# A change to a kernel

A Trainium2 kernel in Tile for eight cores. Each change is traced through the code before it is run; then its result is given, and at the end why.

## The inputs

From the reference program:

~~~python
D_MODEL = 1024
BATCH = 1
SEQ = 1024
DEPTH = 1
PLE_DIM = 256
GRID_W = 64
H_DIFF = 4
DH_DIFF = 64
DV_DIFF = 2 * DH_DIFF
H_NA = 8
DH_NA = 64
WIN_R = 8
WIN_C = 16
N_BUCKETS = 32
MAX_DIST = 128
Q_BLOCK = 128
W_A = H_DIFF * DV_DIFF
W_B = H_NA * DH_NA
D_MIX = W_A + W_B
SPLITS = (
    2 * H_DIFF * DH_DIFF,
    2 * H_DIFF * DH_DIFF,
    W_A,
    W_A,
    W_B,
    W_B,
    W_B,
    W_B,
)
D_IN = sum(SPLITS)
EPS = 1e-6
NEG = -1e30
kernel_name = "hybrid_diffattn_natten_encoder_layer"
_first_inputs = setup_float32
_narrow_inputs = setup_float32
~~~

The reference program's inputs, by name, type and shape, before any split over the cores:

~~~text
x: bfloat16 [1, 1024, 1024]
p: bfloat16 [1, 1, 1024, 256]
norm_g: bfloat16 [1, 1024]
w_in: bfloat16 [1, 1024, 4096]
w_out: bfloat16 [1, 1024, 1024]
q_norm_a: bfloat16 [1, 64]
k_norm_a: bfloat16 [1, 64]
lam_q1: bfloat16 [1, 64]
lam_k1: bfloat16 [1, 64]
lam_q2: bfloat16 [1, 64]
lam_k2: bfloat16 [1, 64]
subln_g: bfloat16 [1, 128]
t5_bias: bfloat16 [32, 4]
q_norm_b: bfloat16 [1, 64]
k_norm_b: bfloat16 [1, 64]
na_rpb: bfloat16 [1, 8, 15, 31]
w_ple_gate: bfloat16 [1, 1024, 1024]
w_ple_proj: bfloat16 [1, 256, 1024]
~~~

## The kernel

This version passes the check below. Parts that the changes do not touch are left out, as marked.

~~~python
import ml_dtypes
import numpy as np
import concourse.bass as bass
import concourse.tile as tile
from concourse import mybir
from concourse.libnrt import PhysicalAddress, get_dma_mask_from_physical, logical_to_physical_core_id
from contextlib import ExitStack
F32 = mybir.dt.float32
BF16 = mybir.dt.bfloat16
F16 = mybir.dt.float16
ACT = mybir.ActivationFunctionType
ALU = mybir.AluOpType
GROUPS = [list(range(8))]
# ... lines 14 to 24 left out
        "p": (None, None, ("core_a", "core_b", "hbm"), None),
        "t5_bias": (None, ("core_a", "core_b")),
        "na_rpb": (None, ("core_a", "core_b", "hbm"), None, None),
    }
def _onehot():
    m = np.zeros((32, 2048), np.float32)
    rel = np.arange(2048) - 1024
    rel[0] = -1023
    bucket = np.zeros(2048, np.int64)
    for start, b in BUCKET_STARTS:
        bucket[rel >= start] = b
    m[bucket, np.arange(2048)] = 1.0
    return m
def _na_masks():
    col = np.zeros((128, 2, 40), np.float32)
    row = np.zeros((128, 12), np.float32)
    for ri in range(4):
        for ci in range(32):
            q = ri * 32 + ci
            for half, base in ((0, max(ci - 8, 0)), (1, min(ci, 24))):
                for cj in range(40):
                    if not base <= cj < base + 16:
                        col[q, half, cj] = NEG
            for j in range(12):
                if not 0 <= j - ri < 8:
                    row[q, j] = NEG
    return np.concatenate([col.reshape(128, 80), row], axis=1)
def kernel(tc, ins, outs):
    nc = tc.nc
    out = outs[0]
    x = ins["x"][0]
    w_in = ins["w_in"][0]
    w_out = ins["w_out"][0]
    w_gate = ins["w_ple_gate"][0]
    w_proj = ins["w_ple_proj"][0]
    p_in = ins["p"][0, 0]
    onehot_d = nc.inline_tensor(_onehot().astype(ml_dtypes.bfloat16), name="onehot")
    blk = np.kron(np.eye(2), np.ones((64, 64))).astype(np.float32)
    cst_d = nc.inline_tensor(np.concatenate([np.eye(128), blk, _na_masks()], axis=1).astype(ml_dtypes.bfloat16), name="cst_d")
    pid = nc.partition_id()
    head = pid // 2
    half = pid % 2
    LW = 1984
    l_dram = nc.dram_tensor("l_line", (128, LW), BF16)
    rpb_dram = nc.dram_tensor("rpb_line", (32, 560), BF16)
    with ExitStack() as es:
        cst = es.enter_context(tc.sbuf_pool(name="cst", bufs=1))
        wk = es.enter_context(tc.sbuf_pool(name="wk", bufs=2))
        ps = es.enter_context(tc.psum_pool(name="ps", bufs=2))
        nc.scalar.preload_act_table_set("natural_log_exp_and_others")
        def bank(shape, dt=F32, name="b"):
            return ps.tile(shape, dt, tag="b", bufs=4, name=name)
        def pair(shape, dt=F32, name="a"):
            return ps.tile(shape, dt, tag="a", bufs=2, name=name)
        wv = w_in.rearrange("(c p) n -> p c n", p=128)
        xr = cst.tile([128, 1024], BF16, name="xr")
        nc.sync.dma_start(out=xr[:], in_=x[:, :])
        grow = cst.tile([128, 1024], BF16, name="grow")
        nc.scalar.dma_start(out=grow[:], in_=ins["norm_g"][0:1, :].to_broadcast([128, 1024]))
        consts = cst.tile([128, 348], BF16, name="consts")
        nc.scalar.dma_start(out=consts[:], in_=cst_d[:, :])
        zrow = cst.tile([32, 64], BF16, name="zrow")
        nc.gpsimd.memset(zrow[:], 0.0)
        nc.gpsimd.dma_start(out=rpb_dram[:, 0:32], in_=zrow[:, 0:32])
        nc.gpsimd.dma_start(out=rpb_dram[:, 497:560], in_=zrow[:, 0:63])
        nc.gpsimd.dma_start(out=rpb_dram[:, 32:497], in_=ins["na_rpb"][0].rearrange("h a b -> h (a b)").to_broadcast([32, 465]))
        po = cst.tile([128, 256], BF16, name="po")
        nc.sync.dma_start(out=po[:], in_=p_in[:, :])
        wos = cst.tile([128, 1024], BF16, name="wos")
        wB = cst.tile([128, 8, 256], BF16, name="wB")
        wA = cst.tile([128, 8, 512], BF16, name="wA")
# ... lines 96 to 104 stand in the diff
        nc.gpsimd.dma_start(out=t5_t[:], in_=ins["t5_bias"][:, :])
        gvec = cst.tile([128, 4], BF16, name="gvec")
        for t, nm, lo in ((2, "q_norm_b", 0), (2, "k_norm_b", 64), (1, "k_norm_a", 0), (1, "k_norm_a", 64),
                          (0, "q_norm_a", 0), (0, "q_norm_a", 64)):
            nc.gpsimd.dma_start(out=gvec[lo:lo + 64, t:t + 1], in_=ins[nm][0].rearrange("(p o) -> p o", o=1))
        t4 = cst.tile([128, 12, 48], BF16, name="t4")
        for ri in range(4):
# ... lines 112 to 126 stand in the diff
        eps_t = cst.tile([128, 1], F32, name="eps_t")
        nc.vector.memset(eps_t[:], EPS)
        epss_t = cst.tile([128, 1], F32, name="epss_t")
        nc.vector.memset(epss_t[:], EPS * 2.0 ** -80)
        sh_t = cst.tile([128, 1], F32, name="sh_t")
        nc.vector.memset(sh_t[:], float(-40 * np.log(2.0)))
        one_t = cst.tile([128, 1], F32, name="one_t")
        nc.vector.memset(one_t[:], 1.0)
        zero_t = cst.tile([128, 1], F32, name="zero_t")
        nc.vector.memset(zero_t[:], 0.0)
        ones_b = cst.tile([128, 640], BF16, name="ones_b")
        nc.vector.memset(ones_b[:], 1.0)
        qb = cst.tile([128, 1024], F16, name="qb")
        kb = cst.tile([128, 1024], F16, name="kb")
        ka = cst.tile([128, 1024], F16, name="ka")
        q1 = cst.tile([128, 512], F16, name="q1")
        q2 = cst.tile([128, 512], F16, name="q2")
        nc.vector.memset(qb[64:128, :], 0.0)
        nc.vector.memset(kb[64:128, :], 0.0)
        nc.vector.memset(q1[64:128, :], 0.0)
        nc.vector.memset(q2[0:64, :], 0.0)
        prn = [[cst.tile([128, 360 if t in (0, 3) else 480], BF16, name="prn%d%d" % (t, c)) for c in range(2)] for t in range(4)]
        for c in range(2):
            nc.gpsimd.memset(prn[0][c][:, 320:360], 0.0)
# ... lines 151 to 157 stand in the diff
        xTa, xTb = xTab[:, 0], xTab[:, 1]
        rstd = cst.tile([128, 1], F32, name="rstd")
        sqx = wk.tile([128, 1024], BF16, tag="prd0", name="sqx")
        nc.scalar.activation(sqx[:], xr[:], ACT.Square, bias=zero_t[:], accum_out=rstd[:])
        xg = wk.tile([128, 1024], F32, tag="nsd", name="xg")
        nc.vector.tensor_tensor(xg[:], xr[:], grow[:], ALU.mult)
        nc.scalar.activation(rstd[:], rstd[:], ACT.Ln, bias=eps_t[:], scale=1.0 / 1024)
        nc.scalar.activation(rstd[:], rstd[:], ACT.Exp, bias=zero_t[:], scale=-0.5)
        xs = [cst.tile([128, 512], F16, name="xs%d" % h) for h in range(2)]
        xn = [cst.tile([128, 4, 128], F16, name="xn%d" % h) for h in range(2)]
        nc.vector.tensor_scalar(xs[0][:], xg[:, 0:512], rstd[:, 0:1], None, ALU.mult)
        nc.scalar.activation(xs[1][:], xg[:, 512:1024], ACT.Copy, scale=rstd[:, 0:1])
        for h in range(2):
            pt = bank([128, 4, 128], F16, name="pt")
            for c in range(4):
                nc.tensor.transpose(pt[:, c, :], xs[h][:, 128 * c:128 * (c + 1)], identh[:])
            if h:
                nc.scalar.copy(xn[h][:], pt[:])
            else:
                nc.vector.tensor_copy(xn[h][:], pt[:])
        with tc.collective(replica_groups=GROUPS, shared_outs=[xTa, xTb], sems=2) as cc:
            ia = cc.remote_dma_broadcast_einops(xTa.rearrange("p r c t -> p r (c t)"), xn[0][:].rearrange("p c t -> p (c t)"), remote_sem=cc.sems[0], repeat="R p f -> S p R f")
# ... lines 180 to 185 stand in the diff
        for j in range(4):
            lps = bank([128, 512], name="lps")
            nc.tensor.matmul(lps[:], lhsT=t5_b[:], rhs=onehot_b[:, 512 * j:512 * (j + 1)], start=True, stop=True)
            if j % 2:
                nc.scalar.copy(lrow[:, 512 * j:512 * (j + 1)], lps[:])
            else:
                nc.vector.tensor_copy(lrow[:, 512 * j:512 * (j + 1)], lps[:])
        woT = cst.tile([128, 8, 128], BF16, name="woT")
        xrT = cst.tile([128, 8, 128], BF16, name="xrT")
        pT = cst.tile([128, 2, 128], BF16, name="pT")
        def transposed(dst, src, n):
            tp = bank([128, n, 128], BF16, name="tp")
            for c in range(n):
                nc.tensor.transpose(tp[:, c, :], src[:, 128 * c:128 * (c + 1)], ident)
# ... lines 200 to 214 stand in the diff
        nc.sync.dma_start(out=wp[:], in_=w_proj.rearrange("(c p) n -> p c n", p=128))
        wo = cst.tile([128, 8, 1024], BF16, name="wo")
        nc.sync.dma_start(out=wo[:], in_=w_out.rearrange("(c p) n -> p c n", p=128))
        bias_na = cst.tile([128, 2, 2, 12, 40], BF16, name="bias_na")
        for c in range(2):
            o = 8 if c == 0 else 0
            nc.vector.tensor_tensor(bias_na[:, c, 0], t4[:, :, o:o + 40],
                                    masks[:, 40 * c:40 * c + 40].unsqueeze(1).to_broadcast([128, 12, 40]), ALU.add)
            nc.vector.tensor_tensor(bias_na[:, c, 1], bias_na[:, c, 0],
                                    masks[:, 80:92].unsqueeze(2).to_broadcast([128, 12, 40]), ALU.add)
        gs = cst.tile([128, 4], F32, name="gs")
        nc.vector.tensor_scalar(gs[:, 0:1], gvec[:, 0:1], 0.125, None, ALU.mult)
        nc.vector.tensor_copy(gs[:, 1:2], gvec[:, 1:2])
        nc.vector.tensor_scalar(gs[0:64, 2:3], gvec[0:64, 2:3], 0.125, None, ALU.mult)
# ... lines 229 to 235 stand in the diff
            t, cc_ = xTc(c)
            return t[:, 4 * sh:4 * sh + 4, cc_, :]
        def xown(c):
            t, cc_ = xTc(c)
            return t[:, :, cc_, bass.ds(half * 64, 64)]
        def acc(pp, w, col, rhs_of, cs):
            for c in cs:
                nc.tensor.matmul(pp, lhsT=w[:, c, col:col + 128], rhs=rhs_of(c), start=(c == 0), stop=(c == 7))
        vz = cst.tile([128, 1024], BF16, name="vz")
        zbs = cst.tile([64, 1024], BF16, name="zbs")
        va = cst.tile([128, 8, 128], BF16, name="va")
        zas = cst.tile([128, 512], F32, name="zas")
        vbn = cst.tile([128, 8, 2, 64], BF16, name="vbn")
        vst = cst.tile([64, 8, 2, 120], BF16, name="vst")
        vg = vz[0:64].rearrange("d (r c) -> d r c", c=64)
        CH = (0, 3, 6, 9, 4, 7, 10, 13)
        pq = [bank([128, 512], name="pq") for _ in range(2)]
        pv_ = [bank([128, 512], name="pv_") for _ in range(2)]
        HI, LO = range(0, 4), range(4, 8)
        for sh in range(2):
            acc(pq[sh][:], wB, 0, lambda c: xhalf(c, sh), HI)
        for sh in range(2):
            acc(pv_[sh][:], wB, 128, lambda c: xhalf(c, sh), HI)
        spb = pair([128, 2, 512], name="spb")
        sqs = [wk.tile([128, 512], BF16, tag="sqn", name="sqn") for _ in range(2)]
        for sh in range(2):
            acc(pq[sh][:], wB, 0, lambda c: xhalf(c, sh), LO)
            nc.scalar.activation(sqs[sh][:], pq[sh][:], ACT.Square, bias=zero_t[:])
        for sh in range(2):
            acc(pv_[sh][:], wB, 128, lambda c: xhalf(c, sh), LO)
            nc.tensor.matmul(spb[:, sh, :], lhsT=blk_b, rhs=sqs[sh][:], start=True, stop=True)
        nc.vector.tensor_copy(vz[:, 0:512], pv_[0][:])
        def rsqrt(src, scale=1.0 / 64):
            rs = wk.tile([128, 512], F32, tag="rsn", name="rsn")
            nc.scalar.activation(rs[:], src, ACT.Ln, bias=eps_t[:], scale=scale)
            nc.scalar.activation(rs[:], rs[:], ACT.Exp, bias=zero_t[:], scale=-0.5)
            return rs
        def scaled(dst, pp, gv, rs, lo, hi, f=lambda a: a):
            nc.vector.scalar_tensor_tensor(dst, f(pp[lo:hi]), gv[lo:hi], f(rs[lo:hi]), ALU.mult, ALU.mult)
        for sh in range(2):
            rs = rsqrt(spb[:, sh, :])
            for c in range(2):
                dst = qb[0:64].rearrange("d (t c r w) -> d t c r w", t=4, c=2, r=4)[:, 2 * sh:2 * sh + 2, c]
                scaled(dst, pq[sh], gqb8, rs, 0, 64, lambda a: a.rearrange("d (t r c w) -> d t r c w", t=2, c=2, r=4)[:, :, :, c])
            scaled(kb[0:64, 512 * sh:512 * (sh + 1)], pq[sh], gqb8, rs, 64, 128)
        nc.scalar.copy(vz[:, 512:1024], pv_[1][:])
        for k, r in enumerate(CH):
            for c in range(2):
                nc.gpsimd.tensor_copy(vst[:, k, c].rearrange("d (r c) -> d r c", c=40), vg[:, r:r + 3, 24 * c:24 * c + 40])
        yb = cst.tile([64, 1024], BF16, name="yb")
        kg = kb[:].rearrange("d (r c) -> d r c", c=64)
        ROWS = ((0, 8, 4, 0, (0, 1, 2), 0), (0, 11, 0, 1, (0, 1, 2, 3), 0),
                (4, 15, 0, 1, (4, 5, 6, 7), 0), (8, 16, 0, 0, (5, 6, 7), 40))
        N = [{} for _ in range(4)]
        def na_scores(t):
            lo, hi, jr, kind, chunks, lead = ROWS[t]
            nk = (hi - lo) * 40
            sp = pair([128, 2, 512], name="sna")
            N[t]["sp"] = sp
            for c in range(2):
                nc.tensor.matmul(sp[:, c, 0:nk].rearrange("q (r c) -> q r c", c=40),
                                 lhsT=qb[:, 256 * t + 128 * c:256 * t + 128 * c + 128],
                                 rhs=kg[:, lo:hi, 24 * c:24 * c + 40], start=True, stop=True)
        def na_soft(t):
            lo, hi, jr, kind, chunks, lead = ROWS[t]
            nr = hi - lo
            nk = nr * 40
            l = wk.tile([128, 2], F32, tag="lna", name="lna")
            for c in range(2):
                ns = wk.tile([128, 440], F32, tag="nsna", name="nsna")
                mx = wk.tile([128, 1], F32, tag="mxna", name="mxna")
                nc.vector.tensor_tensor_reduce(out=ns[:, 0:nk], in0=N[t]["sp"][:, c, 0:nk],
                                               in1=bias_na[:, c, kind, jr:jr + nr, :].rearrange("q r c -> q (r c)"),
                                               scale=-1.0, scalar=3e38, op0=ALU.add, op1=ALU.min, accum_out=mx[:])
                nc.scalar.activation(prn[t][c][:, lead:lead + nk], ns[:, 0:nk], ACT.Exp, bias=mx[:], scale=-1.0, accum_out=l[:, c:c + 1])
            N[t]["l"] = l
        def na_diag(t):
            rl = wk.tile([128, 2], F32, tag="rlna", name="rlna")
            nc.vector.reciprocal(rl[:], N[t]["l"][:])
            dg = wk.tile([128, 2, 128], BF16, tag="dgna", name="dgna")
            for c in range(2):
                nc.vector.tensor_scalar(dg[:, c, :], ident, rl[:, c:c + 1], None, ALU.mult)
            N[t]["dg"] = dg
        def na_flip(t):
            nch = len(ROWS[t][4])
            pts = wk.tile([128, 2, 4, 128], BF16, tag="ptsna", name="ptsna")
            for c in range(2):
                ptp = bank([128, 4, 128], name="ptna")
                for j in range(nch):
                    nc.tensor.matmul(ptp[0:120, j, :], lhsT=prn[t][c][:, 120 * j:120 * j + 120], rhs=N[t]["dg"][:, c, :], start=True, stop=True)
                if c:
                    nc.scalar.copy(pts[0:120, c, 0:nch, :], ptp[0:120, 0:nch, :])
                else:
                    nc.vector.tensor_copy(pts[0:120, c, 0:nch, :], ptp[0:120, 0:nch, :])
            N[t]["pts"] = pts
        def na_av(t):
            chunks = ROWS[t][4]
            op = bank([64, 2, 128], name="ona")
            for c in range(2):
                for j, k in enumerate(chunks):
                    nc.tensor.matmul(op[:, c, :], lhsT=vbn[0:120, k, c, :], rhs=N[t]["pts"][0:120, c, j, :], start=(j == 0), stop=(j == len(chunks) - 1))
            for c in range(2):
                yv = yb[:].rearrange("d (r c) -> d r c", c=64)[:, 4 * t:4 * t + 4, 32 * c:32 * c + 32]
                zv = zbs[:].rearrange("d (r c) -> d r c", c=64)[:, 4 * t:4 * t + 4, 32 * c:32 * c + 32]
                nc.vector.tensor_tensor(yv, op[:, c].rearrange("d (r c) -> d r c", c=32), zv, ALU.mult)
        def b_values(g):
            pvt = bank([128, 4, 2, 64], BF16, name="pvt")
            for j in range(4):
                for c in range(2):
                    nc.tensor.transpose(pvt[0:120, j, c, :], vst[:, 4 * g + j, c], ident[0:64, 0:64])
            nc.vector.tensor_copy(vbn[0:120, 4 * g:4 * g + 4], pvt[0:120])
        def silu(dst, src, lo, hi, n, dt):
            zc = wk.tile([128, n], dt, tag="zc", name="zc")
            nc.vector.tensor_scalar(zc[lo:hi], src, -60.0, None, ALU.max)
            e = wk.tile([128, n], F32, tag="nsd", name="se")
            nc.scalar.activation(e[lo:hi], zc[lo:hi], ACT.Exp, bias=zero_t[lo:hi], scale=-1.0)
# ... lines 352 to 452 stand in the diff
            d["pr"].append(pr)
        def d_diag(i):
            d = D[i]
            rl = wk.tile([128, 2], F32, tag="rld", name="rld")
            nc.vector.reciprocal(rl[:], d["l"][:])
            d["dg"] = []
            for m in range(2):
                dg = wk.tile([128, 128], BF16, tag="dgd%d" % m, name="dgd")
                if m:
                    nc.vector.tensor_scalar(dg[:], ident, rl[:, m:m + 1], neglam[:, 0:1], ALU.mult, ALU.mult)
                else:
                    nc.vector.tensor_scalar(dg[:], ident, rl[:, m:m + 1], None, ALU.mult)
                d["dg"].append(dg)
# ... lines 466 to 496 stand in the diff
        wogs = cst.tile([128, 1024], BF16, name="wogs")
        wog = cst.tile([128, 8, 1024], BF16, tag="xT", name="wog")
        SL = (slice(0, 512), slice(512, 1024))
        def side_wog(n):
            pw = bank([128, 512], name="pw")
            for c in range(8):
                nc.tensor.matmul(pw[:], lhsT=woT[:, c, :], rhs=wg[:, c, SL[n]], start=(c == 0), stop=(c == 7))
            if n:
# ... lines 505 to 535 stand in the diff
            for c in range(8):
                nc.tensor.matmul(pg[:, n, :], lhsT=xrT[:, c, :], rhs=wg[:, c, SL[n]], start=(c == 0), stop=False)
        for n in range(2):
            nc.tensor.matmul(pout[:, n, :], lhsT=ident, rhs=xr[:, SL[n]], start=True, stop=False)
            for h in range(4):
                nc.tensor.matmul(pout[:, n, :], lhsT=rbc[:, h, :], rhs=wo[:, 4 + h, SL[n]], start=False, stop=False)
            for h in range(4):
                nc.tensor.matmul(pg[:, n, :], lhsT=rbc[:, h, :], rhs=wog[:, 4 + h, SL[n]], start=False, stop=False)
        ra = cst.tile([128, 8, 64], BF16, name="ra")
        with tc.collective(replica_groups=GROUPS, shared_outs=[ra[:]], sems=1) as cc:
            i1 = cc.remote_dma_broadcast_einops(ra[:], ya[:].rearrange("p (s f) -> p s f", s=8), remote_sem=cc.sems[0], rearrange="R p S f -> S p R f")
            cc.wait_inc(cc.sems[0], i1, acquire=[ra[:]])
        every_t = cst.tile([128, 2, 8, 512], BF16, tag="wg", name="every")
        every = [every_t[:, n] for n in range(2)]
        ots = [cst.tile([128, 512], BF16, name="ot%d" % n) for n in range(2)]
        for n in range(2):
            for h in range(4):
                nc.tensor.matmul(pg[:, n, :], lhsT=ra[:, 2 * h:2 * h + 2, :], rhs=wog[:, h, SL[n]], start=False, stop=(h == 3))
            for h in range(4):
                nc.tensor.matmul(pout[:, n, :], lhsT=ra[:, 2 * h:2 * h + 2, :], rhs=wo[:, h, SL[n]], start=False, stop=(h == 3))
            e = wk.tile([128, 512], F32, tag="rsn", name="e")
            nc.scalar.activation(e[:], pg[:, n, :], ACT.Sigmoid, bias=zero_t[:])
            nc.vector.tensor_tensor(e[:], e[:], pj[n][:], ALU.mult)
            nc.vector.tensor_tensor(ots[n][:], e[:], pout[:, n, :], ALU.add)
        ov = out[0].rearrange("(r p) f -> p r f", r=8)
        with tc.collective(replica_groups=GROUPS, shared_outs=[every[0], every[1]], sems=2) as cc:
            for arm in tc.SwitchCoreId([mybir.EngineType.Pool, mybir.EngineType.SP], n=128):
                rank = arm.logical % 8
                src = arm.pa.phys
                dst = logical_to_physical_core_id(arm.logical - rank)
                pa = PhysicalAddress.from_phys(dst)
                mask = get_dma_mask_from_physical(src, dst)
                for n in range(2):
                    cc.remote_dma(every[n][:, rank, :], ots[n][:], remote_sem=cc.sems[n], pid=pa.pnc, routing_id=pa.rid, dma_engine_mask=mask)
                if rank == 0:
                    total = sum(bin(get_dma_mask_from_physical(logical_to_physical_core_id(arm.logical + r), src)).count("1") for r in range(8))
                    for n in range(2):
                        cc.wait_inc(cc.sems[n], total, acquire=[every[n]])
                    for n in range(2):
                        nc.sync.dma_start(out=ov[:, :, SL[n]], in_=every[n])
~~~

## The check

Each version is built for the chip and then run in the instruction-level simulator with its race detector on. The run must end, and the outputs must be finite and agree with the reference within bounds. A version can fail by a data race, a semaphore race, a deadlock, NaN or inf, wrong values, a read of memory that it has not written, or a refusal by the build. The simulator fills memory that was never written with NaN and refuses most reads of bytes that still belong to an earlier tile. Tile gives a tile its slot at its first write; tiles of one tag take their slots in the order in which the code first writes them, while other ready work may be reordered; a deadlock over slots is found when the kernel is built.

## Change 1, to the kernel above

~~~diff
--- before.py
+++ after.py
@@ -96,9 +96,6 @@
         for dst, src in ((0, 2048), (64, 2560), (128, 3072), (192, 3584)):
             nc.sync.dma_start(out=wB[:, :, dst:dst + 64], in_=wv[:, :, bass.ds(pid * 64 + src, 64)])
         KA, VA, QA, ZA = 0, 128, 256, 384
-        def load_wA(dst, src):
-            nc.sync.dma_start(out=wA[:, :, dst:dst + 128], in_=wv[:, :, bass.ds(head * 128 + src, 128)])
-        nc.sync.dma_start(out=wos[:], in_=w_out[bass.ds(pid * 128, 128), :])
         onehot_b = cst.tile([32, 2048], BF16, name="onehot_b")
         nc.gpsimd.dma_start(out=onehot_b[:], in_=onehot_d[:, :])
         t5_t = cst.tile([32, 1], BF16, name="t5_t")
@@ -112,15 +109,6 @@
             off = 32 + (3 - ri) * 31 + 15 - 8
             rb = rpb_dram[0:1, off:off + 1]
             nc.sync.dma_start(out=t4[32 * ri:32 * ri + 32], in_=bass.AP(rb.tensor, rb.offset, [[559, 32], [31, 12], [1, 48]]))
-        load_wA(KA, 512)
-        load_wA(VA, 1024)
-        load_wA(QA, 0)
-        load_wA(ZA, 1536)
-        gsub = cst.tile([128, 1], BF16, name="gsub")
-        nc.sync.dma_start(out=gsub[:], in_=ins["subln_g"][0].rearrange("(p o) -> p o", o=1))
-        lam_in = cst.tile([128, 4, 64], BF16, name="lam_in")
-        for j, nm in enumerate(("lam_q1", "lam_k1", "lam_q2", "lam_k2")):
-            nc.sync.dma_start(out=lam_in[:, j, :], in_=ins[nm][0:1, :].to_broadcast([128, 64]))
         ident = consts[:, 0:128]
         blk_b = consts[:, 128:256]
         masks = consts[:, 256:348]
@@ -151,7 +139,7 @@
             nc.gpsimd.memset(prn[1][c][:, 440:480], 0.0)
             nc.gpsimd.memset(prn[2][c][:, 440:480], 0.0)
             nc.gpsimd.memset(prn[3][c][:, 0:40], 0.0)
-        es.enter_context(tc.manual_schedule(engines={mybir.EngineType.PE, mybir.EngineType.Activation, mybir.EngineType.DVE}))
+        es.enter_context(tc.manual_schedule(engines={mybir.EngineType.PE, mybir.EngineType.Activation, mybir.EngineType.DVE, mybir.EngineType.Pool}))
         identh = cst.tile([128, 128], F16, name="identh")
         nc.vector.tensor_copy(identh[:], ident)
         xTab = cst.tile([128, 2, 8, 4, 128], F16, tag="xT", name="xTab")
@@ -180,6 +168,13 @@
             ib = cc.remote_dma_broadcast_einops(xTb.rearrange("p r c t -> p r (c t)"), xn[1][:].rearrange("p c t -> p (c t)"), remote_sem=cc.sems[1], repeat="R p f -> S p R f")
             cc.wait_inc(cc.sems[0], ia, acquire=[xTa])
             cc.wait_inc(cc.sems[1], ib, acquire=[xTb])
+        for dst, src in ((KA, 512), (QA, 0), (VA, 1024), (ZA, 1536)):
+            nc.gpsimd.dma_start(out=wA[:, :, dst:dst + 128], in_=wv[:, :, bass.ds(head * 128 + src, 128)])
+        gsub = cst.tile([128, 1], BF16, name="gsub")
+        nc.gpsimd.dma_start(out=gsub[:], in_=ins["subln_g"][0].rearrange("(p o) -> p o", o=1))
+        lam_in = cst.tile([128, 4, 64], BF16, name="lam_in")
+        for j, nm in enumerate(("lam_q1", "lam_k1", "lam_q2", "lam_k2")):
+            nc.gpsimd.dma_start(out=lam_in[:, j, :], in_=ins[nm][0:1, :].to_broadcast([128, 64]))
         t5_b = cst.tile([32, 128], BF16, name="t5_b")
         nc.vector.tensor_copy(t5_b[:], t5_t[:].to_broadcast([32, 128]))
         lrow = cst.tile([128, 2048], BF16, tag="lrow", name="lrow")
@@ -200,15 +195,15 @@
             nc.vector.tensor_copy(dst[:], tp[:])
         transposed(xrT, xr, 8)
         transposed(pT, po, 2)
-        transposed(woT, wos, 8)
         warm = bank([128, 512], name="warm")
-        for _ in range(5):
+        for _ in range(3):
             nc.tensor.matmul(warm[:], lhsT=ones_b[:, 0:128], rhs=ones_b[:, 128:640], start=True, stop=True)
         nc.sync.dma_start(out=l_dram[:, :], in_=lrow[:, bass.ds(64 - 64 * half, LW)])
         strip = cst.tile([128, 1792], BF16, name="strip")
         for lo, off in ((0, 192), (64, 64 * LW + 64)):
             base = l_dram[0:1, 0:1]
             nc.sync.dma_start(out=strip[lo:lo + 64], in_=bass.AP(base.tensor, base.offset + off, [[LW - 1, 64], [1, 1792]]))
+        nc.sync.dma_start(out=wos[:], in_=w_out[bass.ds(pid * 128, 128), :])
         wg = cst.tile([128, 8, 1024], BF16, tag="wg", name="wg")
         nc.sync.dma_start(out=wg[:], in_=w_gate.rearrange("(c p) n -> p c n", p=128))
         wp = cst.tile([128, 2, 1024], BF16, name="wp")
@@ -229,7 +224,6 @@
         nc.vector.tensor_copy(gs[64:128, 2:3], gvec[64:128, 2:3])
         gqa8, gkaf, gqb8 = gs[:, 0:1], gs[:, 1:2], gs[:, 2:3]
         gsub8 = cst.tile([128, 1], F32, name="gsub8")
-        nc.vector.tensor_scalar(gsub8[:], gsub[:], 0.8, None, ALU.mult)
         def xTc(c):
             return (xTa if c < 4 else xTb), c % 4
         def xhalf(c, sh):
@@ -352,101 +346,88 @@
             nc.scalar.activation(e[lo:hi], e[lo:hi], ACT.Ln, bias=one_t[lo:hi])
             nc.scalar.activation(e[lo:hi], e[lo:hi], ACT.Exp, bias=zero_t[lo:hi], scale=-1.0)
             nc.gpsimd.tensor_tensor(dst, zc[lo:hi], e[lo:hi], ALU.mult)
-        def va_rows(g):
-            pv = bank([128, 4, 128], name="pv")
-            for j in range(4):
+        VP = {}
+        def va_mm(g, part):
+            if part == 0:
+                VP[g] = bank([128, 4, 128], name="pv")
+            for j in (2 * part, 2 * part + 1):
                 for c in range(8):
                     t, cc_ = xTc(c)
-                    nc.tensor.matmul(pv[:, j, :], lhsT=t[:, 4 * g + j, cc_, :], rhs=wA[:, c, VA:VA + 128], start=(c == 0), stop=(c == 7))
-                if j == 1:
-                    yield
-            nc.scalar.copy(va[:, 4 * g:4 * g + 4, :], pv[:])
-            yield
-        pka = pair([128, 2, 512], name="pka")
-        acc(pka[:, 0, :], wA, KA, lambda c: xhalf(c, 0), range(8))
-        na_scores(0)
-        sq0 = wk.tile([128, 512], BF16, tag="sqn", name="sqn")
-        nc.scalar.activation(sq0[:], pka[:, 0, :], ACT.Square, bias=zero_t[:])
-        acc(pka[:, 1, :], wA, KA, lambda c: xhalf(c, 1), range(8))
-        na_soft(0)
-        sq1 = wk.tile([128, 512], BF16, tag="sqn", name="sqn")
-        nc.scalar.activation(sq1[:], pka[:, 1, :], ACT.Square, bias=zero_t[:])
-        spk = [bank([128, 512], name="spk") for _ in range(2)]
-        for sh, sq in enumerate((sq0, sq1)):
-            nc.tensor.matmul(spk[sh][:], lhsT=blk_b, rhs=sq[:], start=True, stop=True)
-        na_scores(1)
-        na_diag(0)
-        rs0 = rsqrt(spk[0][:])
-        na_soft(1)
-        b_values(0)
-        V0, V1 = va_rows(0), va_rows(1)
-        na_flip(0)
-        next(V0)
-        rs1 = rsqrt(spk[1][:])
-        scaled(ka[:, 0:512], pka[:, 0, :], gkaf, rs0, 0, 128)
-        scaled(ka[:, 512:1024], pka[:, 1, :], gkaf, rs1, 0, 128)
-        na_diag(1)
-        silu(zbs[:], vz[64:128, :], 64, 128, 1024, BF16)
-        na_scores(2)
-        next(V0)
-        na_flip(1)
-        na_soft(2)
-        b_values(1)
-        next(V1)
-        na_av(0)
-        na_scores(3)
-        na_diag(2)
-        na_av(1)
-        na_soft(3)
-        na_flip(2)
-        next(V1)
-        na_diag(3)
-        na_av(2)
-        pqa = bank([128, 512], name="pqa")
-        acc(pqa[:], wA, QA, xown, range(8))
-        na_flip(3)
-        sqq = wk.tile([128, 512], BF16, tag="sqn", name="sqn")
-        nc.scalar.activation(sqq[:], pqa[:], ACT.Square, bias=zero_t[:])
-        na_av(3)
-        spq = bank([128, 512], name="spq")
-        pza = bank([128, 512], name="pza")
-        nc.tensor.matmul(spq[:], lhsT=blk_b, rhs=sqq[:], start=True, stop=True)
-        acc(pza[:], wA, ZA, xown, range(8))
-        rsq = rsqrt(spq[:])
-        scaled(q1[0:64], pqa, gqa8, rsq, 0, 64)
-        scaled(q2[64:128], pqa, gqa8, rsq, 64, 128)
+                    nc.tensor.matmul(VP[g][:, j, :], lhsT=t[:, 4 * g + j, cc_, :], rhs=wA[:, c, VA:VA + 128], start=(c == 0), stop=(c == 7))
+        def va_out(g):
+            nc.scalar.copy(va[:, 4 * g:4 * g + 4, :], VP[g][:])
+        K = {}
+        def ka_mm(sh):
+            if sh == 0:
+                K["p"] = pair([128, 2, 512], name="pka")
+            acc(K["p"][:, sh, :], wA, KA, lambda c: xhalf(c, sh), range(8))
+        def ka_sq(sh):
+            K["sq", sh] = wk.tile([128, 512], BF16, tag="sqn", name="sqk")
+            nc.scalar.activation(K["sq", sh][:], K["p"][:, sh, :], ACT.Square, bias=zero_t[:])
+        def ka_sum(sh):
+            K["sp", sh] = bank([128, 512], name="spk")
+            nc.tensor.matmul(K["sp", sh][:], lhsT=blk_b, rhs=K["sq", sh][:], start=True, stop=True)
+        def ka_rs(sh):
+            K["rs", sh] = rsqrt(K["sp", sh][:])
+        def ka_out(sh):
+            scaled(ka[:, 512 * sh:512 * (sh + 1)], K["p"][:, sh, :], gkaf, K["rs", sh], 0, 128)
+        def qa_mm():
+            K["q"] = bank([128, 512], name="pqa")
+            acc(K["q"][:], wA, QA, xown, range(8))
+        def qa_sq():
+            K["qsq"] = wk.tile([128, 512], BF16, tag="sqn", name="sqq")
+            nc.scalar.activation(K["qsq"][:], K["q"][:], ACT.Square, bias=zero_t[:])
+        def qa_sum():
+            K["qs"] = bank([128, 512], name="spq")
+            nc.tensor.matmul(K["qs"][:], lhsT=blk_b, rhs=K["qsq"][:], start=True, stop=True)
+        def qa_rs():
+            K["qr"] = rsqrt(K["qs"][:])
+        def qa_out():
+            scaled(q1[0:64], K["q"], gqa8, K["qr"], 0, 64)
+            scaled(q2[64:128], K["q"], gqa8, K["qr"], 64, 128)
+        def za_mm():
+            K["z"] = bank([128, 512], name="pza")
+            acc(K["z"][:], wA, ZA, xown, range(8))
+        def za_silu():
+            silu(zas[:], K["z"][:], 0, 128, 512, F32)
+        def zb_silu():
+            silu(zbs[:], vz[64:128, :], 64, 128, 1024, BF16)
+        rbc = cst.tile([128, 4, 128], BF16, name="rbc")
         rb_ = cst.tile([64, 8, 128], BF16, name="rb_")
-        with tc.collective(replica_groups=GROUPS, shared_outs=[rb_[:]], sems=1) as cc:
-            i2 = cc.remote_dma_broadcast_einops(rb_[:], yb[:].rearrange("d (s f) -> d s f", s=8), remote_sem=cc.sems[0], rearrange="R p S f -> S p R f")
-            cc.wait_inc(cc.sems[0], i2, acquire=[rb_[:]])
-        rbc = cst.tile([128, 4, 128], BF16, name="rbc")
-        rv = rb_[:].rearrange("d (h e) f -> d h e f", e=2)
-        nc.sync.dma_start(out=rbc[0:64], in_=rv[:, :, 0])
-        nc.sync.dma_start(out=rbc[64:128], in_=rv[:, :, 1])
-        lp = cst.tile([128, 2], F32, name="lp")
-        for j in range(2):
-            scr = wk.tile([128, 64], F32, tag="lamscr", name="lamscr")
-            nc.vector.tensor_tensor_reduce(out=scr[:], in0=lam_in[:, 2 * j, :], in1=lam_in[:, 2 * j + 1, :], scale=1.0, scalar=0.0,
-                                           op0=ALU.mult, op1=ALU.add, accum_out=lp[:, j:j + 1])
-        le = cst.tile([128, 2], F32, name="le")
-        nc.scalar.activation(le[:], lp[:], ACT.Exp, bias=zero_t[:])
+        def send_yb():
+            with tc.collective(replica_groups=GROUPS, shared_outs=[rb_[:]], sems=1) as cc:
+                i2 = cc.remote_dma_broadcast_einops(rb_[:], yb[:].rearrange("d (s f) -> d s f", s=8), remote_sem=cc.sems[0], rearrange="R p S f -> S p R f")
+                cc.wait_inc(cc.sems[0], i2, acquire=[rb_[:]])
+            rv = rb_[:].rearrange("d (h e) f -> d h e f", e=2)
+            nc.sync.dma_start(out=rbc[0:64], in_=rv[:, :, 0])
+            nc.sync.dma_start(out=rbc[64:128], in_=rv[:, :, 1])
         neglam = cst.tile([128, 1], F32, name="neglam")
-        nc.vector.tensor_sub(neglam[:], le[:, 1:2], le[:, 0:1])
-        nc.vector.tensor_scalar(neglam[:], neglam[:], 0.2, None, ALU.subtract)
-        nc.vector.tensor_scalar(neglam[:], neglam[:], 2.0 ** 96, -2.0 ** 96, ALU.min, ALU.max)
+        def lam_all():
+            nc.vector.tensor_scalar(gsub8[:], gsub[:], 0.8, None, ALU.mult)
+            lp = cst.tile([128, 2], F32, name="lp")
+            for j in range(2):
+                scr = wk.tile([128, 64], F32, tag="lamscr", name="lamscr")
+                nc.vector.tensor_tensor_reduce(out=scr[:], in0=lam_in[:, 2 * j, :], in1=lam_in[:, 2 * j + 1, :], scale=1.0, scalar=0.0,
+                                               op0=ALU.mult, op1=ALU.add, accum_out=lp[:, j:j + 1])
+            le = cst.tile([128, 2], F32, name="le")
+            nc.scalar.activation(le[:], lp[:], ACT.Exp, bias=zero_t[:])
+            nc.vector.tensor_sub(neglam[:], le[:, 1:2], le[:, 0:1])
+            nc.vector.tensor_scalar(neglam[:], neglam[:], 0.2, None, ALU.subtract)
+            nc.vector.tensor_scalar(neglam[:], neglam[:], 2.0 ** 96, -2.0 ** 96, ALU.min, ALU.max)
         ya = cst.tile([128, 512], BF16, name="ya")
         D = [{} for _ in range(4)]
+        def d_qk(i, m):
+            D[i]["sp", m] = pair([128, 1024], name="sd")
+            for j in range(2):
+                nc.tensor.matmul(D[i]["sp", m][:, 512 * j:512 * (j + 1)], lhsT=(q1, q2)[m][:, 128 * i:128 * (i + 1)], rhs=ka[:, 512 * j:512 * (j + 1)], start=True, stop=True)
         def d_soft(i, m):
             d = D[i]
             if m == 0:
                 d["l"] = wk.tile([128, 2], F32, tag="ld", name="ld")
                 d["pr"] = []
-            sp = pair([128, 1024], name="sd")
-            for j in range(2):
-                nc.tensor.matmul(sp[:, 512 * j:512 * (j + 1)], lhsT=(q1, q2)[m][:, 128 * i:128 * (i + 1)], rhs=ka[:, 512 * j:512 * (j + 1)], start=True, stop=True)
             ns = wk.tile([128, 1024], F32, tag="nsd", name="nsd")
             mx = wk.tile([128, 1], F32, tag="mxd", name="mxd")
-            nc.vector.tensor_tensor_reduce(out=ns[:], in0=sp[:], in1=strip[:, 768 - 256 * i:1792 - 256 * i],
+            nc.vector.tensor_tensor_reduce(out=ns[:], in0=d["sp", m][:], in1=strip[:, 768 - 256 * i:1792 - 256 * i],
                                            scale=-1.0, scalar=3e38, op0=ALU.add, op1=ALU.min, accum_out=mx[:])
             pr = wk.tile([128, 1024], BF16, tag="prd%d" % m, name="prd")
             nc.scalar.activation(pr[:], ns[:], ACT.Exp, bias=mx[:], scale=-1.0, accum_out=d["l"][:, m:m + 1])
@@ -466,31 +447,34 @@
             d["at"] = wk.tile([128, 8, 128], BF16, tag="at", name="at")
         def d_flip(i, g):
             d = D[i]
-            ptp = bank([128, 4, 128], name="ptd")
+            d["pt", g] = bank([128, 4, 128], name="ptd")
             for j in range(4):
                 kc = 4 * g + j
                 for m in range(2):
-                    nc.tensor.matmul(ptp[:, j, :], lhsT=d["pr"][m][:, 128 * kc:128 * (kc + 1)], rhs=d["dg"][m][:], start=(m == 0), stop=(m == 1))
-            if g and i % 2:
-                nc.vector.tensor_copy(d["at"][:, 4 * g:4 * g + 4, :], ptp[:])
+                    nc.tensor.matmul(d["pt", g][:, j, :], lhsT=d["pr"][m][:, 128 * kc:128 * (kc + 1)], rhs=d["dg"][m][:], start=(m == 0), stop=(m == 1))
+        def d_ev(i, g, eng):
+            d = D[i]
+            if eng:
+                nc.vector.tensor_copy(d["at"][:, 4 * g:4 * g + 4, :], d["pt", g][:])
             else:
-                nc.scalar.copy(d["at"][:, 4 * g:4 * g + 4, :], ptp[:])
+                nc.scalar.copy(d["at"][:, 4 * g:4 * g + 4, :], d["pt", g][:])
+        O = {}
         def d_av(i):
-            d = D[i]
-            d["o"] = bank([128, 256], name="o")
+            if i % 2 == 0:
+                O["o", i // 2] = bank([128, 512], name="o")
             for kc in range(8):
-                nc.tensor.matmul(d["o"][:, 0:128], lhsT=va[:, kc, :], rhs=d["at"][:, kc, :], start=(kc == 0), stop=(kc == 7))
-            d["sq"] = wk.tile([128, 128], BF16, tag="sqs", name="sqs")
-            nc.scalar.activation(d["sq"][:], d["o"][:, 0:128], ACT.Square, bias=zero_t[:], scale=2.0 ** -40)
-        def d_norm(i):
-            d = D[i]
-            sl = slice(128 * i, 128 * (i + 1))
-            o, sp = d["o"][:, 0:128], d["o"][:, 128:256]
-            nc.tensor.matmul(sp, lhsT=ones_b[:, 0:128], rhs=d["sq"][:], start=True, stop=True)
-            rs = wk.tile([128, 128], F32, tag="rss", name="rss")
+                nc.tensor.matmul(O["o", i // 2][:, 128 * (i % 2):128 * (i % 2) + 128], lhsT=va[:, kc, :], rhs=D[i]["at"][:, kc, :], start=(kc == 0), stop=(kc == 7))
+        def d_sq(h):
+            O["sq", h] = wk.tile([128, 256], BF16, tag="sqs", name="sqs")
+            nc.scalar.activation(O["sq", h][:], O["o", h][:, 0:256], ACT.Square, bias=zero_t[:], scale=2.0 ** -40)
+        def d_norm(h):
+            sl = slice(256 * h, 256 * (h + 1))
+            o, sp = O["o", h][:, 0:256], O["o", h][:, 256:512]
+            nc.tensor.matmul(sp, lhsT=ones_b[:, 0:128], rhs=O["sq", h][:], start=True, stop=True)
+            rs = wk.tile([128, 256], F32, tag="rss", name="rss")
             nc.scalar.activation(rs[:], sp, ACT.Ln, bias=epss_t[:], scale=1.0 / 128)
             nc.scalar.activation(rs[:], rs[:], ACT.Exp, bias=sh_t[:], scale=-0.5)
-            zm = wk.tile([128, 128], F32, tag="zm", name="zm")
+            zm = wk.tile([128, 256], F32, tag="zm", name="zm")
             nc.vector.scalar_tensor_tensor(zm[:], sp, 2.0 ** 48, zas[:, sl], ALU.is_lt, ALU.mult)
             nc.vector.scalar_tensor_tensor(zm[:], o, gsub8[:, 0:1], zm[:], ALU.mult, ALU.mult)
             nc.vector.tensor_tensor(ya[:, sl], zm[:], rs[:], ALU.mult)
@@ -505,31 +489,101 @@
                 nc.scalar.copy(wogs[:, SL[n]], pw[:])
             else:
                 nc.vector.tensor_copy(wogs[:, SL[n]], pw[:])
+        def send_wog():
+            with tc.collective(replica_groups=GROUPS, shared_outs=[wog[:]], sems=1) as cc:
+                inc = cc.remote_dma_broadcast_einops(wog[:], wogs[:], remote_sem=cc.sems[0], repeat="R p f -> S p R f")
+                cc.wait_inc(cc.sems[0], inc, acquire=[wog[:]])
+        ka_mm(0)
+        na_scores(0)
+        ka_sq(0)
+        ka_mm(1)
+        na_soft(0)
+        na_scores(1)
+        qa_mm()
+        na_diag(0)
+        ka_sq(1)
+        na_soft(1)
+        ka_sum(0)
+        ka_sum(1)
+        na_flip(0)
+        b_values(0)
+        ka_rs(0)
+        qa_sq()
+        va_mm(0, 0)
+        ka_out(0)
+        na_diag(1)
+        ka_rs(1)
+        qa_sum()
+        na_scores(2)
+        na_flip(1)
+        ka_out(1)
+        zb_silu()
+        na_soft(2)
+        va_mm(0, 1)
+        va_out(0)
+        qa_rs()
+        na_scores(3)
+        b_values(1)
+        qa_out()
+        na_av(0)
+        na_diag(2)
+        va_mm(1, 0)
+        na_soft(3)
+        d_qk(0, 0)
+        na_av(1)
+        na_flip(2)
+        va_mm(1, 1)
         d_soft(0, 0)
+        d_qk(0, 1)
+        va_out(1)
+        na_diag(3)
+        na_av(2)
+        na_flip(3)
+        lam_all()
+        za_mm()
         d_soft(0, 1)
+        d_qk(1, 0)
+        na_av(3)
+        send_yb()
+        d_soft(1, 0)
+        transposed(woT, wos, 8)
+        d_diag(0)
+        d_flip(0, 0)
+        d_flip(0, 1)
+        d_ev(0, 0, 0)
+        d_qk(1, 1)
+        d_soft(1, 1)
         side_wog(0)
-        silu(zas[:], pza[:], 0, 128, 512, F32)
-        d_diag(0)
-        d_soft(1, 0)
+        d_ev(0, 1, 1)
+        d_qk(2, 0)
+        d_av(0)
+        za_silu()
         side_wog(1)
-        with tc.collective(replica_groups=GROUPS, shared_outs=[wog[:]], sems=1) as cc:
-            inc = cc.remote_dma_broadcast_einops(wog[:], wogs[:], remote_sem=cc.sems[0], repeat="R p f -> S p R f")
-            cc.wait_inc(cc.sems[0], inc, acquire=[wog[:]])
-        for i in range(4):
+        send_wog()
+        for i in range(1, 4):
+            if i < 3:
+                d_soft(i + 1, 0)
+            d_diag(i)
             d_flip(i, 0)
+            d_flip(i, 1)
+            d_ev(i, 0, 0)
             if i < 3:
+                d_qk(i + 1, 1)
                 d_soft(i + 1, 1)
-            d_flip(i, 1)
-            if i < 3:
-                d_diag(i + 1)
+            if i < 2:
+                d_qk(i + 2, 0)
+            d_ev(i, 1, 1)
             d_av(i)
-            if i < 2:
-                d_soft(i + 2, 0)
-            d_norm(i)
+            if i == 1:
+                d_sq(0)
+            if i == 2:
+                d_norm(0)
         pj = [bank([128, 512], name="pj%d" % n) for n in range(2)]
         for n in range(2):
             for c in range(2):
                 nc.tensor.matmul(pj[n][:], lhsT=pT[:, c, :], rhs=wp[:, c, SL[n]], start=(c == 0), stop=(c == 1))
+        d_sq(1)
+        d_norm(1)
         pg = pair([128, 2, 512], name="pg")
         pout = pair([128, 2, 512], name="pout")
         for n in range(2):
~~~

### Trace

1. Hunks in order.
 - h1: drops `load_wA` and the early `wos` load on sync.
 - h2: drops the four `wA` loads, `gsub` and `lam_in` on sync.
 - h3: adds Pool to `manual_schedule`.
 - h4: issues the `wA`, `gsub` and `lam_in` loads from gpsimd after the first collective's waits.
 - h5: `transposed(woT, wos, 8)` leaves its place, warm matmuls go 5 to 3, and the `wos` load follows `strip`.
 - h6: the `gsub8` write leaves its place.
 - h7: the straight code becomes functions. `d_qk` is split from `d_soft`, touching tags "a", "b", "sqn", "rsn" and "nsd".
 - h8: `d_flip`/`d_ev` split; `o` becomes one [128,512] bank per two query blocks; `sqs`, `rss` and `zm` widen to 256.
 - h9: the new call order, with `send_yb`, `send_wog`, `lam_all` and `transposed(woT…)` inside it.

2. Moved loads. Who writes `wA` before `ka_mm(0)`? The gpsimd loop does, KA, QA, VA, ZA, into 0, 256, 128, 384, the same columns and sources as before. The first reads come later in the code, so Tile adds their waits. A plain load may be issued from gpsimd: the Trainium skill's DMA page has SWDGE take direct copies, and ties only transpose to HWDGE. No cast is new, since sync carried the same dtypes. Each `wA` load has 128x8 runs of 256 bytes. `wos` is loaded before `transposed(woT, wos, 8)`, which precedes `side_wog(0)`. `gsub8` is written in `lam_all()`, before `d_norm(0)`; `neglam` there too, before `d_diag(0)`.

3. Pool in written order. Could a Pool instruction stand behind a wait that depends on it? If the collective waits sit on Pool, the order is: first exchange, `wA` loads, `vst` copies, the `zbs` product, `send_yb`, the `zas` product, `send_wog`. `send_yb` needs `yb`, which needs `na_av(0..3)`, which need `zbs`, earlier on Pool. The `zas` product feeds only `d_norm`, later. All eight cores run this same order, and no earlier exchange needs a later one's data. No cycle is visible.

4. Tag "a", 2 slots. `spb` is read by `rsqrt` before `ka_mm(0)`. `pka` takes one slot until `ka_out(1)`, and `sna`0 the other. Does `na_scores(1)` need `pka`'s slot? With a free pool it takes `sna`0's, read by `na_soft(0)` just above. Strict rotation would also have stopped the former code, where `na_scores(1)` preceded the `scaled(ka…)` lines and `na_soft(1)` stood ahead of them on DVE. So the pool is not a rotation. `sna`2 follows `na_soft(1)` into that slot; `sna`3 follows `ka_out(1)`, which frees `pka`. `d_qk(0,0)` follows `na_soft(3)`; `d_qk(0,1)` follows `d_soft(0,0)`; `d_qk(1,0)` follows `d_soft(0,1)`; `d_qk(1,1)` follows `d_soft(1,0)`; `d_qk(2,0)` follows `d_soft(1,1)`.

5. Loop over query blocks. i=1: `d_soft(2,0)`, then `d_qk(2,1)`, `d_soft(2,1)`, `d_qk(3,0)`. i=2: `d_soft(3,0)` reads that, then `d_qk(3,1)`, `d_soft(3,1)`. i=3 issues no score. Every `D[i]["sp", m]` exists before its read, and at most two score pairs live. `pg` and `pout` come after all are read.

6. Tag "b", 4 slots, first half. `pqa` lives from `qa_mm()` to `qa_out()`. At `na_flip(0)` it stands beside `spk`0 and `spk`1, leaving one slot. Can the second `ptna` get a bank? The first is freed by its DVE copy, which stands behind only `na_soft(1)` and earlier DVE work that does not need the second bank. The second is freed by an ACT copy standing before `ka_rs(0)`, so `b_values(0)` gets it. At `na_flip(1)` the live ones are `pqa`, `pv`0 and `spq`; `spk`1 was freed by `ka_rs(1)`. Again one slot serves c=0 and then c=1. `va_out(0)` and `qa_rs()` then free two before `b_values(1)`.

7. Tag "b", second half. At `na_flip(2)`: `pv`1, `ona`1, and two `ptna` make four, each released by lines before its successor. `pza` lives from `za_mm()` to `za_silu()`; with `ptd`0, `ptd`1 and `pw` it makes four, and `d_ev(0, 0, 0)` has already freed one. `o` for query blocks 0 and 1 lives until `d_norm(0)` at i=2; beside two `ptd` banks that is three. At i=2 `o` for query blocks 2 and 3 is first written after both `d_ev` lines. At the end `o` and `pj`0, `pj`1 make three.

8. Does sharing one bank between two query blocks spoil sums? `d_av(1)` starts at columns 128:256, and its first matmul clears the bits of the whole bank. By the Trainium skill's PSUM page only bits are cleared, not data, and query block 0's group of eight had stopped. The `sp` group at 256:512 starts after query block 1's stop, being ordered by `O["sq", h]`. Nothing accumulates onto 0:256 again. Pair h uses `zas` and `ya` columns 256h to 256h+255, so query block i lands at 128i. ACT and DVE reads of that tile are of one bank, and Tile orders same-bank accesses within a tensor.

9. Work pool, 2 slots each. "sqn": `qa_sq` comes after `ka_sum(0)`. "rsn": `qa_rs` comes after `ka_out(1)`. "nsd": `za_silu`'s `se` is released by the Pool product; meanwhile `ns` for (2,0) takes a slot already read by ACT. "ptsna": `na_flip(2)` comes after `na_av(0)`. "dgna": `na_diag(2)` after `na_flip(1)`. "prd0": pr(2,0) after `d_flip(0, 1)`; pr(3,0) after query block 1's flips. "ld": l(2) may take l(0)'s place after `d_diag(0)`. "at" tiles are read by `d_av(i)` before a third is written.

10. `wog` shares "xT" with `xTab`. Is a reader of `xTab` left after `send_wog()`? The last is `za_mm()`, earlier; `va_mm(1, 1)` and `qa_mm()` are earlier still. The collective's `shared_outs=[wog[:]]` carries the peers' readiness as before.

11. Operands. `d_norm` gives each DVE instruction one PSUM input (`sp` or `o`) and one SBUF tensor. The Pool products read `zc` and `e`, both SBUF. `rss`, `zm` and `sqs` add 2.5 KiB per partition in total; the visible tiles come to about 184 KiB against about 208 usable, so space holds.

12. Weighing. No fault follows from the printed lines. The riskiest change is the "b" tag at `na_flip(0)` and `na_flip(1)` with three long-lived banks, closed by `nc.vector.tensor_copy(pts[0:120, c, 0:nch, :], …)`, which frees the single slot before c=1. The residual risk is Pool's fixed order around the collectives, whose inner instructions are not printed. The forecast is a pass.

Verdict before the run: it passes the check (chance of passing: 82 in 100).

### Result

The version passed the check.

## Why change 1 passed

A near version read memory that it had not written, or went out of bounds:

~~~text
concourse.bass_interp.WorkerFailure: Worker process crashed during simulation: 1 (exit code 1), 2 (exit code 1), 3 (exit code 1), 4 (exit code 1), 5 (exit code 1), 6 (exit code 1), 7 (exit code 1), 8 (exit code 1)
Worker 1 raised RuntimeError: Attempt to read data for psum tensor o_913 (id: 59) accessed memory that's potentially conflicting with
- ptd_840 (line 76, id: 53)
(The other workers' errors are in this exception's `raised`, and on stderr.)
~~~

From that version to this one:

~~~diff
--- before.py
+++ after.py
@@ -462,14 +462,14 @@
         def d_av(i):
             if i % 2 == 0:
-                O["o"] = bank([128, 512], name="o")
+                O["o", i // 2] = bank([128, 512], name="o")
             for kc in range(8):
-                nc.tensor.matmul(O["o"][:, 128 * (i % 2):128 * (i % 2) + 128], lhsT=va[:, kc, :], rhs=D[i]["at"][:, kc, :], start=(kc == 0), stop=(kc == 7))
-        def d_sq():
-            O["sq"] = wk.tile([128, 256], BF16, tag="sqs", name="sqs")
-            nc.scalar.activation(O["sq"][:], O["o"][:, 0:256], ACT.Square, bias=zero_t[:], scale=2.0 ** -40)
+                nc.tensor.matmul(O["o", i // 2][:, 128 * (i % 2):128 * (i % 2) + 128], lhsT=va[:, kc, :], rhs=D[i]["at"][:, kc, :], start=(kc == 0), stop=(kc == 7))
+        def d_sq(h):
+            O["sq", h] = wk.tile([128, 256], BF16, tag="sqs", name="sqs")
+            nc.scalar.activation(O["sq", h][:], O["o", h][:, 0:256], ACT.Square, bias=zero_t[:], scale=2.0 ** -40)
         def d_norm(h):
             sl = slice(256 * h, 256 * (h + 1))
-            o, sp = O["o"][:, 0:256], O["o"][:, 256:512]
-            nc.tensor.matmul(sp, lhsT=ones_b[:, 0:128], rhs=O["sq"][:], start=True, stop=True)
+            o, sp = O["o", h][:, 0:256], O["o", h][:, 256:512]
+            nc.tensor.matmul(sp, lhsT=ones_b[:, 0:128], rhs=O["sq", h][:], start=True, stop=True)
             rs = wk.tile([128, 256], F32, tag="rss", name="rss")
             nc.scalar.activation(rs[:], sp, ACT.Ln, bias=epss_t[:], scale=1.0 / 128)
@@ -576,5 +576,5 @@
             d_av(i)
             if i == 1:
-                d_sq()
+                d_sq(0)
             if i == 2:
                 d_norm(0)
@@ -583,5 +583,5 @@
             for c in range(2):
                 nc.tensor.matmul(pj[n][:], lhsT=pT[:, c, :], rhs=wp[:, c, SL[n]], start=(c == 0), stop=(c == 1))
-        d_sq()
+        d_sq(1)
         d_norm(1)
         pg = pair([128, 2, 512], name="pg")
~~~

The easiest place to break was the new shared bank for two query blocks in `d_av`. In the loop `d_sq(0)` runs at i=1, but `d_norm(0)` only at i=2, after `d_av(2)` has already made a second `o` tile. The first tile must therefore still be reachable under its own name. `O["o", i // 2] = bank([128, 512], name="o")` keeps both, and `O["o", h][:, 0:256]` picks query blocks 0 and 1 at i=2.

The near version wrote `O["o"]`. There `d_norm(0)` at i=2 got the second tile, and the matching `d_sq()` result of the first. The first tile's last use was then `d_sq()` at i=1, so its slot could be released, and at i=2 columns 128:256 of the new tile were taken as data though `d_av(2)` had written only 0:128. A read of columns 0:256 of that tile at this point reaches 128:256, which `d_av(3)` has not yet written. Those bytes still belonged to an earlier `ptd` tile, which fits the message's `o_913` against `ptd_840`. It is the only read of an `o` tile in that version that reaches columns not yet written: `sp` at 256:512 is filled by its matmul, and each `d_sq()` stands after both query blocks of its tile.

The rule is the checker's: most reads of bytes that a tile has not written and that belong to an earlier tile are refused. The `wait_inc` calls on `rb_` and `wog` hold no engine by themselves, and later uses of the acquired buffers wait.

On a chip. No chip run of this version is shown, and a pass in the simulator leaves that open.

The trace in hindsight. One detail of the trace is false: step 11 gives each DVE instruction of `d_norm` a PSUM input, but the last, `nc.vector.tensor_tensor(ya[:, sl], zm[:], rs[:], ALU.mult)`, reads two SBUF tensors and none from PSUM, which breaks no rule. The outcome was reached by step 8, which closes the bank shared by two query blocks (only bits cleared, `sp` after both groups), and by step 7, which keeps the first `o` until `d_norm(0)` at i=2. Neither asked whether the name `O["o", h]` still means the first tile there, and step 12 ranked another place riskiest.

Step 3's doubt is settled: `wait_inc` holds no engine by default. Step 4's free-pool reading rests on an inference about the builder; the clean build fits it. The space estimate in step 11 holds.

To carry over. When tiles are kept in a dict and a later stage runs one iteration behind, check that each key still names the tile of that iteration, not one made since and only partly written.
